# A change to a kernel

A Trainium2 kernel in Tile. Each change is traced through the code before it is run; then its result is given, and at the end why.

## The inputs

From the reference program:

~~~python
D_MODEL = 2048
BATCH = 1
SEQ = 512
DEPTH = 1
D_SSM = D_MODEL
SSM_HEAD_DIM = 64
N_SSM_HEADS = D_SSM // SSM_HEAD_DIM
SSM_GROUPS = 4
D_STATE = 128
CONV_WIDTH = 4
CONV_PAD = (2, 1)
CHUNK = 128
D_XBC = D_SSM + 2 * SSM_GROUPS * D_STATE
N_ATTN_HEADS = D_MODEL // 128
QK_NOPE_DIM = 128
QK_ROPE_DIM = 64
V_HEAD_DIM = 128
D_ATTN = N_ATTN_HEADS * V_HEAD_DIM
Q_LORA = 3 * D_MODEL // 8
KV_LORA = D_MODEL // 4
Q_BLOCK = 128
ROPE_THETA = 10000.0
EPS = 1e-6
D_IN = D_SSM + D_XBC + 2 * N_SSM_HEADS + Q_LORA + KV_LORA + QK_ROPE_DIM + D_ATTN + 2 * D_MODEL
kernel_name = "bidir_hybrid_ssd_mla_gated_merge"
_drawn_inputs = setup_inputs
def setup_inputs(seed: int = 0) -> dict:
    key = jax.random.key(seed)
    ks = jax.random.split(key, 24)
    f32 = jnp.float32
    def nrm(k, shape, fan_in):
        return jax.random.normal(k, shape, f32) * (fan_in ** -0.5)
    def gain(k, shape):
        return 1.0 + 0.02 * jax.random.normal(k, shape, f32)
    def a_log(k):
        return jnp.log(jax.random.uniform(k, (DEPTH, N_SSM_HEADS), f32, minval=1.0, maxval=16.0))
    def dt_bias(k):
        lo, hi = math.log(0.001), math.log(0.1)
        dt = jnp.exp(jax.random.uniform(k, (DEPTH, N_SSM_HEADS), f32) * (hi - lo) + lo)
        return dt + jnp.log(-jnp.expm1(-dt))
    x = jax.random.normal(ks[0], (BATCH, SEQ, D_MODEL), f32)
    offsets = jax.random.randint(ks[1], (BATCH, 1), 0, 4096, dtype=jnp.int32)
    positions = (jnp.arange(SEQ, dtype=jnp.int32)[None, :] + offsets).astype(jnp.int32)
    return {
        "x": x,
        "positions": positions,
        "norm_w": gain(ks[2], (DEPTH, D_MODEL)),
        "w_in": nrm(ks[3], (DEPTH, D_MODEL, D_IN), D_MODEL),
        "conv_w": nrm(ks[4], (DEPTH, CONV_WIDTH, D_XBC), CONV_WIDTH),
        "conv_b": 0.02 * jax.random.normal(ks[5], (DEPTH, D_XBC), f32),
        "a_log_fwd": a_log(ks[6]),
        "a_log_bwd": a_log(ks[7]),
        "dt_bias_fwd": dt_bias(ks[8]),
        "dt_bias_bwd": dt_bias(ks[9]),
        "d_skip": gain(ks[10], (DEPTH, N_SSM_HEADS)),
        "ssm_norm_w": gain(ks[11], (DEPTH, D_SSM)),
        "q_norm_w": gain(ks[12], (DEPTH, Q_LORA)),
        "w_uq": nrm(ks[13], (DEPTH, Q_LORA, N_ATTN_HEADS * (QK_NOPE_DIM + QK_ROPE_DIM)), Q_LORA),
        "kv_norm_w": gain(ks[14], (DEPTH, KV_LORA)),
        "w_ukv": nrm(ks[15], (DEPTH, KV_LORA, N_ATTN_HEADS * (QK_NOPE_DIM + V_HEAD_DIM)), KV_LORA),
        "w_proj_ssm": nrm(ks[16], (DEPTH, D_SSM, D_MODEL), D_SSM),
        "w_proj_attn": nrm(ks[17], (DEPTH, D_ATTN, D_MODEL), D_ATTN),
        "w_out": nrm(ks[18], (DEPTH, D_MODEL, D_MODEL), D_MODEL),
        "final_norm_w": gain(ks[19], (D_MODEL,)),
    }
def setup_inputs(seed=0):
    import zlib
    import numpy as np
    out = dict(_drawn_inputs(seed))
    spreads = {}
    factors = {'norm_w': 3.88,
     'conv_b': 29.896,
     'd_skip': 64.0,
     'ssm_norm_w': 49.088,
     'q_norm_w': 8.0,
     'w_uq': 2.819,
     'kv_norm_w': 8.0,
     'final_norm_w': 8.487}
    for name, (base, spread) in spreads.items():
        noise = np.random.default_rng([zlib.crc32(name.encode()), seed]).standard_normal(out[name].shape)
        drawn = base * np.exp(spread * noise) if base else spread * noise
        out[name] = __import__('jax').numpy.asarray(drawn.astype(out[name].dtype))
    for name, factor in factors.items():
        out[name] = (out[name] * factor).astype(out[name].dtype)
    return out
~~~

## The kernel

This version passes the check below. Parts that the changes do not touch are left out, as marked.

~~~python
import math
from collections import deque
import numpy as np
import concourse.bacc as bacc
import concourse.bass as bass
import concourse.tile as tile
from concourse import mybir
from concourse.bass_utils import run_bass_kernel_spmd
F32 = mybir.dt.float32
F32R = mybir.dt.float32r
I32 = mybir.dt.int32
AF = mybir.ActivationFunctionType
ALU = mybir.AluOpType
AX = mybir.AxisListType
P = 128
D = 2048
SEQ = 512
# ... lines 18 to 28 left out
C_SSM, C_XBC, C_DT, C_QA, C_KVA, C_KR, C_ZA, C_GS, C_GA = 0, 2048, 5120, 5184, 5952, 6464, 6528, 8576, 10624
# ... lines 30 to 34 left out
V_NORM, V_CW, V_CB, V_SN, V_QN, V_KN, V_DTB, V_ALOG = 0, 16, 112, 136, 152, 158, 162, 163
# ... lines 36 to 39 left out
def _split_const(v, bits):
    parts, rest = [], v
    for b in bits:
# ... lines 43 to 45 left out
        parts.append(part)
        rest -= part
    parts.append(float(np.float32(rest)))
    return parts
PI_PARTS = _split_const(TWO_PI, (11, 11))
MAGIC = 1.5 * 2.0 ** 23
AHEAD = 60
LOAD_AHEAD = 160
def build(tc, a):
# ... lines 55 to 57 left out
    def open_pool(name, bufs=1, side="left", **kw):
# ... lines 59 to 62 left out
    def close_pool(name):
        opened.pop(name).__exit__(None, None, None)
    manual = tc.manual_schedule(engines={mybir.EngineType.PE})
    manual.__enter__()
    cm_ps = tc.tile_pool(name="ps", bufs=1, space=bass.MemoryType.PSUM)
    ps = cm_ps.__enter__()
# ... lines 69 to 73 left out
    gp = open_pool("gp")
    wp = open_pool("wp")
# ... lines 76 to 85 left out
    xbc_d = [[scratch(f"xbc_d{g}_{i}") for i in range(6)] for g in range(GROUPS)]
    qkv_d = [scratch(f"qkv_d{i}") for i in range(10)]
    rq_d, rkv_d = scratch("rq_d"), scratch("rkv_d")
    zs_d, gs_d, ga_d, ms_d = ([[scratch(f"{n}{t}_{b}") for b in range(4)] for t in range(TT)]
# ... lines 90 to 92 left out
    h_d = {w: scratch(f"h_{w}", 2048) for w in ("x21", "S3")}
    OPS = ("x11", "x12", "x21", "x22", "S1", "S2", "S3", "S4")
    yn_d, o_d = ({w: scratch(f"{n}_{w}", 2048) for w in OPS} for n in ("yn", "o"))
# ... lines 96 to 105 left out
    def mm(n="mm"):
        return ps.tile([P, SEQ], F32, tag="mm", bufs=3, name=n)
    def pa(n="pa"):
        return ps.tile([P, SEQ], F32, tag="pa", bufs=2, name=n)
    def pb(n="pb"):
        return ps.tile([P, SEQ], F32, tag="pb", bufs=2, name=n)
    def pc(n="pc"):
        return ps.tile([P, SEQ], F32, tag="pc", bufs=1, name=n)
    ahead = [0]
    def wchunk(src, n):
        with tc.high_priority(offset=ahead[0]):
            raw = wp.tile([P, 1024], F32, tag="wraw", bufs=3, name="wraw")[:, :n]
            nc.sync.dma_start(raw, src)
            h = wp.tile([P, 1024], F32R, tag="wh", bufs=3, name="wh")[:, :n]
            l = wp.tile([P, 1024], F32R, tag="wl", bufs=3, name="wl")[:, :n]
            act.copy(h, raw)
            (dve if ahead[0] else pool).tensor_sub(l, raw, h.bitcast(F32))
        return h, l
    def mm3(out, wh, wl, xh, xl, start, stop):
        pe.matmul(out, wh, xh, start=start, stop=False)
        pe.matmul(out, wh, xl, start=False, stop=False)
        pe.matmul(out, wl, xh, start=False, stop=stop)
    def gemm(out, chunks, xh, xl):
        total = sum(c[2] for c in chunks)
        for src, k0, nk in chunks:
            h, l = wchunk(src, nk * P)
            for k in range(nk):
                mm3(out, h[:, k * P:(k + 1) * P], l[:, k * P:(k + 1) * P],
                    xh[:, k0 + k, :], xl[:, k0 + k, :], k0 + k == 0, k0 + k == total - 1)
# ... lines 135 to 153 left out
    for t in range(TT):
# ... lines 155 to 165 left out
        for i in range(2):
            cs = slice(i * D // 2, (i + 1) * D // 2)
            if t >= TT - 2 and i == 1:
                act.activation(xt[:, cs], xt[:, cs], AF.Copy, scale=r)
            else:
                dve.tensor_scalar_mul(xt[:, cs], xt[:, cs], r)
        xs_t.append(xt)
    tps = [mm(), mm(), mm(), pa(), pa(), pb(), pb(), pc()]
    def x_turn(k, t):
        pe.transpose(tps[k % 8][:, t * P:(t + 1) * P], xs_t[t][:, k * P:(k + 1) * P], ident)
    def x_out(k):
        nw = vec[:, V_NORM + k:V_NORM + k + 1]
        act.activation(h_h[:, k, :], tps[k % 8], AF.Copy, scale=nw)
# ... lines 179 to 185 left out
    for k in range(8):
        tps[k] = (mm, mm, mm, pa, pa, pb, pb, pc)[k]()
# ... lines 188 to 193 left out
    def in_gemm(tile_i, n="mm"):
        return gemm(mm(n), win(tile_i), h_h, h_l)
# ... lines 196 to 203 left out
    for _ in range(5):
# ... lines 205 to 208 left out
    ahead[0] = AHEAD
# ... lines 210 to 214 left out
    def dt_make(new):
# ... lines 216 to 220 left out
        tc.keep_in_program_order(act.activation(an, vec[0:64, V_ALOG:V_ALOG + 1], AF.Exp))
# ... lines 222 to 239 left out
    def dt_turn():
        tp = pb()
# ... lines 242 to 246 left out
    def dt_sums():
        sm = pa()
# ... lines 249 to 252 left out
        tot = pb()
# ... lines 254 to 257 left out
    def r_sum(sq, n, new):
        rp = pc("rp")
        pe.matmul(rp, ones, sq, start=True, stop=True)
        vv = new("vv")
        dve.tensor_scalar(vv, rp, 1.0 / n, EPS, ALU.mult, ALU.add)
        return small_rsqrt(vv, SEQ, new)
    class Fill:
        def __init__(self):
            self.q = deque()
            self.done = set()
        def add(self, key, gen):
            self.q.append((key, gen))
        def step(self):
            key, gen = self.q[0]
            try:
                return next(gen)
            except StopIteration:
                self.q.popleft()
# ... lines 276 to 283 stand in the diff
        def all(self):
            while self.q:
                self.step()
    def run(gen):
        for _ in gen:
            pass
    def gemm_steps(out, chunks, xh, xl):
        total = sum(c[2] for c in chunks)
        for src, k0, nk in chunks:
            h, l = wchunk(src, nk * P)
            for k in range(nk):
                mm3(out, h[:, k * P:(k + 1) * P], l[:, k * P:(k + 1) * P],
                    xh[:, k0 + k, :], xl[:, k0 + k, :], k0 + k == 0, k0 + k == total - 1)
                yield 3
    fill = Fill()
    def st(name):
        return gp.tile([P, SEQ], F32, tag="st", bufs=3, name=name)
    def conv_silu(pst, ch, o, new):
        w = lambda k: vec[:, V_CW + ch * CW + k:V_CW + ch * CW + k + 1]
        acc = new("cacc")
        act.activation(acc, pst, AF.Identity, bias=vec[:, V_CB + ch:V_CB + ch + 1], scale=w(2))
# ... lines 305 to 309 left out
    def xbc_gen(g, i, new):
        p_ = mm("xbc")
        yield from gemm_steps(p_, win(T_XBC + 6 * g + i), h_h, h_l)
        put(xbc_d[g][i], conv_silu(p_, (4 * g + i, 16 + g, 20 + g)[max(0, i - 3)], st("xbc"), new))
    def za_gen(i):
        p_ = mm("za")
        yield from gemm_steps(p_, win(T_ZA + i), h_h, h_l)
        g_ = st("za")
        act.activation(g_, p_, AF.Silu)
        put(za_d[i], g_)
    def qkv_gen(i, sq, new):
        p_ = mm("qkv")
        yield from gemm_steps(p_, win(T_QKV + i), h_h, h_l)
        g_ = st("qkv")
# ... lines 324 to 331 left out
    def split_into(hi_, lo_, raw, sign=1):
        if sign == 1:
            act.copy(hi_, raw)
            dve.tensor_sub(lo_, raw, hi_.bitcast(F32))
        else:
            act.activation(hi_, raw, AF.Copy, scale=-1.0)
            dve.scalar_tensor_tensor(lo_, raw, -1.0, hi_.bitcast(F32), ALU.mult, ALU.subtract)
    def view4(t):
        return t.rearrange("p (k t) -> p k t", k=4)
    def raw_load(src, q):
        t = wp.tile([P, 1024], F32, tag="wraw", bufs=3, name="xraw")
        nc.sync.dma_start(t, src[:, q * 1024:(q + 1) * 1024])
        return t
    class Ops:
        def __init__(self, src):
            self.src, self.raws, self.view = src, {}, {}
        def load(self, which):
            self.raws[which] = [raw_load(self.src[which], q) for q in range(2)]
        def split(self, which, op):
            for q, t in enumerate(self.raws.pop(which)):
                ks = slice(4 * q, 4 * q + 4)
                split_into(op[:, 0, ks], op[:, 1, ks], view4(t), -1 if which == "S2" else 1)
            self.view[which] = lambda s, j, i: op[:, s, j, i * P:(i + 1) * P]
    def w_load(t, w, cp, kh, cb, m):
        with tc.high_priority(offset=LOAD_AHEAD):
            nc.sync.dma_start(t, a[w][cp, kh, cb, m])
        return t
    def w_more(t, w, cp, kh, cb, m, ahead_=AHEAD):
        with tc.high_priority(offset=ahead_):
            pool.dma_start(t, a[w][cp, kh, cb, m], accum_op=ALU.add)
    def w_split(raw):
        with tc.high_priority(offset=AHEAD):
            h = wp.tile([P, 1024], F32R, tag="wh", bufs=3, name="wh")
            l = wp.tile([P, 1024], F32R, tag="wl", bufs=3, name="wl")
            split_into(h, l, raw)
        return h, l
    def w_tile(tag):
        with tc.high_priority(offset=LOAD_AHEAD):
            if tag == "w":
                return wp.tile([P, 1024], F32, tag="wraw", bufs=3, name="wraw")
            return cols.tile([P, 1024], F32, tag=tag, bufs=4, name=tag)
    def sum_tile(tag):
        if tag == "kk" or tag == "u" and kk:
            return kk.tile([P, SEQ], F32, tag="kk", bufs=2, name=tag)
        return part_.tile([P, SEQ], F32, tag=tag, bufs=2, name=tag)
    def evict(banks, tag):
        out = []
        with tc.high_priority(offset=AHEAD):
            for b in banks:
                out.append(sum_tile(tag))
                act.copy(out[-1], b)
        return out
    later = deque()
    def after(n, f):
        later.append([n, f])
    def product_done():
        for e in later:
# ... lines 389 to 401 stand in the diff
            if extra:
                extra(m, raw)
            if pre and m == 2:
                pre()
            for i in range(2):
                for jj in range(2):
                    j = 2 * m + jj
                    xh, xl = op(0, j, i), op(1, j, i)
                    wh, wl = (t[:, jj * 512:(jj + 1) * 512] for t in (h, l))
                    pe.matmul(bs[i], xh, wh, start=(j == 0), stop=False)
# ... lines 412 to 419 stand in the diff
        def __init__(self, w, ops, r, done, fetch=None, hooks=None):
            self.w, self.ops, self.r, self.done = w, ops, r, done
            self.fetch, self.hooks = fetch or (lambda t, b: None), hooks or {}
        def hook(self, cp, name):
            for f in self.hooks.get((cp, name), ()):
                f()
        def op(self, which):
            return self.ops.view[which]
        def pre(self, t0, b):
            return lambda: [self.fetch(t0 + i, b) for i in range(2)]
        def minus_r(self, out, x, y):
            (dve.tensor_sub if self.r == 1 else dve.tensor_add)(out, x, y)
        def r_sum(self, out, x, y):
            if self.r == 1:
                dve.tensor_add(out, x, y)
            else:
                dve.scalar_tensor_tensor(out, x, -1.0, y, ALU.mult, ALU.subtract)
        def first(self, cp, name):
            return product(name, self.op("x11"), lambda m: w_load(w_tile("w"), self.w, cp, 0, 0, m))
        def second(self, cp, p1, out, extra=None, name="P2"):
            C = yield from product(name, self.op("x12"), lambda m: w_load(w_tile("w"), self.w, cp, 1, 0, m), extra,
                                   self.pre(0, 2 * cp))
            for i in range(2):
                o = out(i)
                (dve.tensor_add if self.r == 1 else dve.tensor_sub)(o, p1[i], C[i])
                self.done(i, 2 * cp, o)
        def head(self):
            a = evict((yield from self.first(0, "P1")), "p1")
# ... lines 448 to 469 stand in the diff
                with tc.high_priority(offset=AHEAD):
                    dve.tensor_add(raw, raw, Y[m])
# ... lines 472 to 494 stand in the diff
            A = yield from product("P7", self.op("S3"), lambda m: Y[m], None, self.pre(2, 2 * cp + 1))
            for i in range(2):
                self.minus_r(p5[i], p5[i], A[i])
                self.done(2 + i, 2 * cp + 1, p5[i])
                dve.tensor_add(u[i], u[i], A[i])
            self.hook(cp, "P7")
            A = yield from product("P4", self.op("x22"), lambda m: X[m], None, self.pre(2, 2 * cp))
            for i in range(2):
                self.r_sum(u[i], u[i], A[i])
                self.done(2 + i, 2 * cp, u[i])
            self.hook(cp, "P4")
    h_ops = Ops(h_d)
# ... lines 507 to 509 left out
    s_op = {w: so.tile([P, 2, 8, 256], F32R, name=w) for w in ("S1", "S2", "S4")}
    def h_sums(q):
# ... lines 512 to 520 left out
        x21, x22 = whole("x21", 1, 0), whole("x22", 1, 1)
        put(h_d["x21"][:, cs], x21)
        dve.tensor_sub(x22, x21, x22)
        keep("S1", x22)
        x11 = whole("x11", 0, 0)
        s3 = sxq("s3")
        dve.tensor_sub(s3, x11, x21)
        put(h_d["S3"][:, cs], s3)
        dve.tensor_sub(x11, x22, x11)
        keep("S2", x11)
        x12 = whole("x12", 0, 1)
        dve.tensor_add(x12, x12, x11)
        keep("S4", x12)
    for i in range(6):
        run(xbc_gen(0, (4, 5, 0, 1, 2, 3)[i], sxt))
        if i in (1, 3):
            h_sums(i // 2)
    dt_make(sxd)
    close_pool("sx")
    def h_part(which, t0, q):
# ... lines 541 to 549 stand in the diff
        h_ops.view[w] = lambda s, j, i, k0=k0, t0=t0: (h_h, h_l)[s][:, k0 + j, t0 + i * P:t0 + (i + 1) * P]
    wx = open_pool("wx", reuse_waits="tile")
    cols = part_ = wx
    for tag, n, w in (("X", 4, 1024), ("p1", 2, SEQ), ("p5", 2, SEQ), ("u", 2, SEQ), ("pad", 2, SEQ), ("Y", 4, 1024)):
        for _ in range(n):
            wx.tile([P, w], F32, tag=tag, bufs=n, name=f"{tag}_place")
    kk = None
    def gate(f, dst):
        def done(t, b, o):
            act.activation(o, o, f)
            put(dst[t][b], o)
        return done
    def h_back():
        h_ops.raws["x21"] = []
        for q in range(2):
            t = w_tile("Y")
            nc.sync.dma_start(t, h_d["x21"][:, q * 1024:(q + 1) * 1024])
# ... lines 567 to 572 stand in the diff
            run(p_.pair(cp))
    close_pool("wx")
    close_pool("so")
    sp = open_pool("sp", reuse_waits="tile")
    scn = sp.tile([P, 2 * SEQ], F32, name="scn")
    act.dma_start(scn, a["scn"])
    scan_f, scan_b = scn[:, :SEQ], scn[:, SEQ:]
    dsk = sp.tile([P, P], F32, name="dsk")[:, :NH]
# ... lines 581 to 603 left out
    def add_fill(kind, n):
        for _ in range(n):
            if kind == "za":
                fill.add("za", za_gen(za_left.pop(0)))
            else:
                i = qkv_left.pop(0)
                fill.add("qkv", qkv_gen(i, sq_q if i < 6 else sq_kv, tmp2))
    def rsqrt1(v):
        return small_rsqrt(v, 1, lambda n: hi.tile([P, 1], F32, tag={"rt": "mx", "rr": "nm"}[n], bufs=4, name=n))
    def y_norm(c, g, y):
        z = st("z")
        nc.sync.dma_start(z, zs_d[c][g])
        dve.tensor_mul(y, y, z)
# ... lines 617 to 623 stand in the diff
            pe.transpose(tp[:, i * P:(i + 1) * P], y[:, i * P:(i + 1) * P], ident)
        for i in range(4):
            k = 4 * g + i
            act.activation(y[:, i * P:(i + 1) * P], tp[:, i * P:(i + 1) * P], AF.Copy,
                           scale=vec[:, V_SN + k:V_SN + k + 1] if g < 2 else vneg[:, k - 8:k - 7])
        d = yn_d[f"x{c // 2 + 1}{g // 2 + 1}"].rearrange("p (k t) -> p k t", k=8)
        put(d[:, 4 * (g % 2):4 * (g % 2) + 4, c % 2 * P:(c % 2 + 1) * P], y.rearrange("p (k t) -> p k t", k=4))
    turns = deque()
    def ssd_group(g):
# ... lines 633 to 641 left out
        def transposed(src):
            tp = pb()
# ... lines 644 to 651 left out
            def f():
                tp = transposed(xs)
                act.copy(xT[:, :, ct * P:(ct + 1) * P], tp.rearrange("p (c k) -> p c k", c=TT))
            return f
        if g:
            fill.until(("xbc", g))
        nc.sync.dma_start(BT, xbc_d[g][4])
        nc.sync.dma_start(CT, xbc_d[g][5])
        xss = []
        for ct in range(4):
            xss.append(tmp2("xs"))
            nc.sync.dma_start(xss[ct], xbc_d[g][ct])
        act.copy(c_h, CT)
        pool.tensor_sub(c_l, CT, c_h.bitcast(F32))
        if g + 1 < GROUPS:
            for i in range(6):
# ... lines 668 to 679 stand in the diff
            dt_sums()
        post_b()
        for ct in range(4):
            post_x(ct, xss[ct])()
        gap()
        yo = sw.tile([P, TT, SEQ], F32, tag="yo", name="yo")
        yoh = yo.rearrange("p c (h k) -> p c h k", h=HPG)
        S = [None, None]
# ... lines 688 to 695 left out
        def state(dd, c, xw):
            loc = pa("loc")
            mm3(loc, b_h[:, c, :], b_l[:, c, :], xw[0], xw[1], True, True)
            if S[dd] is None:
                S[dd] = sw.tile([P, HPG, 64], F32, tag=f"S{dd}", name=f"S{dd}")
                dve.tensor_copy(flat(S[dd]), loc)
            else:
                s_ = S[dd]
                dve.tensor_mul(s_, s_, bc_heads(dec[:, c, dd * NH + g * HPG:dd * NH + (g + 1) * HPG], 64))
                dve.tensor_add(flat(s_), flat(s_), loc)
# ... lines 706 to 710 left out
        def offdiag(dd, c, s_):
            off = pa("off")
            cs = slice(c * P, (c + 1) * P)
            mm3(off, c_h[:, cs], c_l[:, cs], s_[0], s_[1], True, True)
# ... lines 715 to 720 left out
        for i in range(3):
# ... lines 722 to 725 left out
            if turns:
                y_turn(*turns.popleft())
# ... lines 728 to 731 left out
        def cb_make(c):
            cs = slice(c * P, (c + 1) * P)
            cb = pb("cb")
# ... lines 735 to 740 left out
        def seg_make(c, q):
            h0 = g * HPG + q * 4
            sums = []
            for dd, mask in ((0, scan_f), (1, scan_b)):
# ... lines 745 to 747 left out
                sums.append(tmp2("sum"))
# ... lines 749 to 761 left out
        def diag(c, q, G):
            if q == 0:
                ybs[c] = pc("yb")
# ... lines 765 to 768 left out
            if q == 1:
# ... lines 770 to 772 left out
                turns.append((c, g, y))
        last = None
        for c in range(TT):
            cb_make(c)
            for q in range(2):
                G = seg_make(c, q)
                gap()
                if q == 0 and turns:
                    y_turn(*turns.popleft())
# ... lines 782 to 786 left out
        y_turn(*turns.popleft())
        diag(*last)
        if g == 2:
            put(rkv_d, r_sum(sq_kv, KL, tmp2))
        if g == 1:
            put(rq_d, r_sum(sq_q, QL, tmp2))
# ... lines 793 to 795 left out
    fill.run(60)
    y_turn(*turns.popleft())
# ... lines 798 to 810 left out
    def compressed(i0, n, r_d, vcol, xh, xl):
        R = aw.tile([P, SEQ], F32, tag="R", bufs=2, name="R")
        nc.sync.dma_start(R, r_d)
        for i in range(n):
            raw = aw.tile([P, SEQ], F32, tag="raw", bufs=6, name="raw")
            nc.sync.dma_start(raw, qkv_d[i0 + i])
            w = vec[:, vcol + i:vcol + i + 1]
            dve.scalar_tensor_tensor(raw, raw, w, R, ALU.mult, ALU.mult)
# ... lines 819 to 825 stand in the diff
    dve.tensor_copy(ang, posi)
    dve.tensor_scalar_mul(ang, ang, cst[:, K_INV:K_INV + 1])
    dve.tensor_scalar(nn, ang, 1.0 / TWO_PI, MAGIC, ALU.mult, ALU.add)
    dve.tensor_scalar(nn, nn, -MAGIC, None, ALU.add)
    dve.tensor_scalar(nh_, nn, 2.0 ** -11, MAGIC, ALU.mult, ALU.add)
    dve.tensor_scalar(nh_, nh_, -MAGIC, 2.0 ** 11, ALU.add, ALU.mult)
    dve.tensor_sub(nl_, nn, nh_)
    c1, c2, c3 = PI_PARTS
    for q_, c_ in ((nh_, c1), (nl_, c1), (nh_, c2), (nl_, c2), (nn, c3)):
        dve.scalar_tensor_tensor(ang, q_, -c_, ang, ALU.mult, ALU.add)
    def wrap(t):
        dve.tensor_scalar(nn, t, math.pi, -TWO_PI, ALU.is_gt, ALU.mult)
        dve.tensor_add(t, t, nn)
        dve.tensor_scalar(nn, t, -math.pi, TWO_PI, ALU.is_lt, ALU.mult)
# ... lines 840 to 850 stand in the diff
        act.dma_start(k2[qd * 32:(qd + 1) * 32, :], kr_d[32:64, :])
    dve.tensor_mul(o1, k1, cosT)
    dve.tensor_mul(kt, k2, sinT)
    dve.tensor_sub(o1, o1, kt)
    dve.tensor_mul(o2, k2, cosT)
    dve.tensor_mul(kt, k1, sinT)
    dve.tensor_add(o2, o2, kt)
    for qd in range(4):
        r_ = slice(qd * 32, (qd + 1) * 32)
        act.copy(kra[r_, :], (o1, o2)[qd % 2][r_, :])
    pool.memset(krb.bitcast(F32), 0.0)
    for qd in range(2):
        r_ = slice(qd * 32, (qd + 1) * 32)
        dve.tensor_sub(krb[r_, :], (o1, o2)[qd][r_, :], kra[r_, :].bitcast(F32))
    fill.all()
    ahead[0] = AHEAD
    close_pool("aw")
    close_pool("hp")
    at = open_pool("at", side="right", reuse_waits="tile")
    qrs, vs, qks = {}, {}, {}
    def at_t(name):
        return at.tile([P, SEQ], F32, tag="t", bufs=8, name=name)
    def rope_gen(hg):
        t1 = mm("t1")
        yield from gemm_steps(t1, [(a["wur"][hg, 0], 0, 6)], cq_h, cq_l)
# ... lines 876 to 878 left out
        yield None
        t2 = mm("t2")
        yield from gemm_steps(t2, [(a["wur"][hg, 1], 0, 6)], cq_h, cq_l)
        q2, qa = at_t("q2"), at_t("qa")
        dve.tensor_mul(qa, t2, sinT)
        dve.tensor_mul(q2, t2, cosT)
# ... lines 885 to 887 left out
        for j, s_ in enumerate((q1, q2)):
            act.copy(qr[:, j, :], s_)
            dve.tensor_sub(qr[:, 2 + j, :], s_, qr[:, j, :].bitcast(F32))
        qrs[hg] = qr
        yield None
    def v_gen(hg):
# ... lines 894 to 896 left out
        for i in range(2):
            wh, wl = wchunk(a["wv"][hg, i], 1024)
            for t2 in range(2):
                vp = mm("vp")
                for t in (2 * t2, 2 * t2 + 1):
                    o = vp[:, (t % 2) * 256:(t % 2 + 1) * 256]
                    tk = slice(t * P, (t + 1) * P)
                    for k in range(4):
                        s_ = slice(k * 256, (k + 1) * 256)
                        pe.matmul(o, ckv_h[:, k, tk], wh[:, s_], start=(k == 0), stop=False)
                        pe.matmul(o, ckv_h[:, k, tk], wl[:, s_], start=False, stop=False)
                        pe.matmul(o, ckv_l[:, k, tk], wh[:, s_], start=False, stop=(k == 3))
                        yield 1.5
                vv = vp.rearrange("p (t c) -> p t c", t=2)
                sl = (slice(None), slice(2 * t2, 2 * t2 + 2), slice(i * 256, (i + 1) * 256))
                act.copy(v_h[sl], vv)
                dve.tensor_sub(v_l[sl], vv, v_h[sl].bitcast(F32))
            yield None
    def qk_gen(hd):
        qp = mm("qp")
        yield from gemm_steps(qp, [(a["wun"][hd], 0, 6)], cq_h, cq_l)
# ... lines 918 to 920 left out
        kp = mm("kp")
        yield from gemm_steps(kp, [(a["wk"][hd], 0, 4)], ckv_h, ckv_l)
# ... lines 923 to 932 left out
    def chain(*gens):
        for g_ in gens:
            yield from g_
    def part(gen):
        for n in gen:
            if n is None:
                return
            yield n
    rv = chain(rope_gen(0), v_gen(0))
    for i in range(4):
        fill.add("rv", part(rv))
    fill.add(("qk", 0), qk_gen(0))
    for hd in range(1, AH):
        fill.add(("qk", hd), qk_gen(hd))
        if hd % 4 == 1 and hd < 12:
            rv = chain(rope_gen(hd // 4 + 1), v_gen(hd // 4 + 1))
        if hd < 12 and hd % 4:
            for _ in range(2 if hd % 4 == 3 else 1):
                fill.add(("rv", hd), part(rv))
    fill.until(("qk", 0))
    fill.run(15)
    heads = {}
    def scores(hd, t):
        qh, ql, kh, kl, stack, zt = qks[hd]
        tk = slice(t * P, (t + 1) * P)
        s = pa("s")
# ... lines 959 to 964 left out
        dve.tensor_reduce(mx, s, AX.X, ALU.max)
        dve.tensor_scalar_mul(nm, mx, -SCALE)
        pr = at_t("pr")
        act.activation(pr, s, AF.Exp, bias=nm, scale=SCALE, accum_out=sm_)
# ... lines 969 to 971 left out
    def trans(hd, t):
        tk = slice(t * P, (t + 1) * P)
        pt_h, pt_l, prs = heads[hd]
        tp = pb()
# ... lines 976 to 980 left out
    def pv(hd, bank=pc):
        pt_h, pt_l, _ = heads.pop(hd)
        v_h, v_l = vs[hd // 4]
        zt = qks.pop(hd)[5]
# ... lines 985 to 995 left out
    def sums(src, cs):
        def cp(d, s_):
            return lambda: pool.dma_start(src[d][:, cs], src[s_][:, cs])
        def add(d, s_):
            return lambda: pool.dma_start(src[d][:, cs], src[s_][:, cs], accum_op=ALU.add, max_dma_last_dim=2048)
        return [(cp("S3", "x11"), cp("S1", "x21")), (add("S3", "x21"), add("S1", "x22")), (cp("S2", "S3"),),
                (add("S2", "x22"),), (cp("S4", "S2"),), (add("S4", "x12"),)]
    for step in sums(yn_d, slice(0, 2048)):
        for f in step:
            f()
    xa = xb = None
    def slot(which):
        op_pool, tag, n = (xa, "opa", 2) if which in ("x11", "x12") else (xb, "opb", 5)
        return op_pool.tile([P, 2, 8, 256], F32R, tag=tag, bufs=n, name=f"{which}_")
    y_ops, o_ops = Ops(yn_d), Ops(o_d)
    def L(ops, w):
        return lambda: ops.load(w)
# ... lines 1013 to 1020 stand in the diff
        nc.sync.dma_start(fetched[t, b], ga_d[t][b])
        fetched["m", t, b] = sum_tile("ms")
        nc.sync.dma_start(fetched["m", t, b], ms_d[t][b])
    def done_ps(t, b, o):
        dve.tensor_mul(o, o, fetched.pop((t, b)))
        nc.sync.dma_start(ms_d[t][b], o)
    def done_pa(t, b, o):
        dve.tensor_mul(o, o, fetched.pop((t, b)))
        dve.tensor_add(o, o, fetched.pop(("m", t, b)))
        def turn():
# ... lines 1031 to 1033 left out
            if b < 2:
                o_ = st("turned")
# ... lines 1036 to 1041 left out
        after(1, turn)
    m_raw, mg = {}, {}
    def m_load(b):
        return lambda: m_raw.update({b: [raw_load(m_d[b], q) for q in range(2)]})
    def m_split(b):
        def f():
            t = mg[b] = xb.tile([P, 2, 4, SEQ], F32R, tag="opb", bufs=5, name="m")
            for q, r_ in enumerate(m_raw.pop(b)):
                split_into(t[:, 0, 2 * q:2 * q + 2], t[:, 1, 2 * q:2 * q + 2], r_.rearrange("p (k t) -> p k t", k=2))
# ... lines 1051 to 1057 stand in the diff
        for i in range(2):
            tt = 2 * len(big) + i
            act.dma_start(t[:, i], a["x"][tt * P:(tt + 1) * P, :])
        big.append(t)
# ... lines 1062 to 1073 stand in the diff
        (1, "P3"): [m_split(0), m_load(1)], (1, "P7"): [m_split(1)]})
    for hd in range(AH):
        pt_h = at.tile([P, TT, SEQ], F32R, tag="pt_h", bufs=2, name="pt_h")
        pt_l = at.tile([P, TT, SEQ], F32R, tag="pt_l", bufs=2, name="pt_l")
        heads[hd] = (pt_h, pt_l, {})
        fill.until(("qk", hd))
        unit = 3 if hd < 12 else 2 if hd < AH - 1 else 7
        early = unit if hd < AH - 1 else 0
        scores(hd, 0)
        if hd:
            fill.run(early)
            trans(hd - 1, 3)
        fill.run(2 * early)
        scores(hd, 1)
        fill.run(3 * early)
        if hd:
            pv(hd - 1)
        if hd == 12:
            for step in sums(o_d, slice(0, 1024)):
                for f in step:
# ... lines 1094 to 1096 left out
        fill.run(3 * unit)
        trans(hd, 1)
        fill.run(2 * unit)
        scores(hd, 3)
        fill.run(3 * unit)
        trans(hd, 2)
        fill.run(3 * unit)
        if hd == AH - 2:
            fill.all()
            close_pool("ap")
            xa = part_ = open_pool("xa", reuse_waits="tile")
            for w in ("x11", "x12"):
                y_ops.load(w)
                y_ops.split(w, slot(w))
            kk = kp_
            fill.add("head", wps.head())
    fill.run(12)
    trans(AH - 1, 3)
    fill.run(24)
# ... lines 1116 to 1128 stand in the diff
    for cg in range(4):
        fw.append(xa.tile([P, SEQ], F32, tag=("p1", "p5")[cg // 2], bufs=2, name=f"fw{cg}"))
        act.dma_start(fw[cg], a["fnw"][:, cg * SEQ:(cg + 1) * SEQ].broadcast_to([P, SEQ]))
    ssf = few(16).rearrange("p (t b) -> p t b", t=TT)
    last_w = {}
    def xo(t, cg):
        return big[t // 2][:, t % 2, cg * SEQ:(cg + 1) * SEQ]
    def out_chunk(acc, t, kc, h, l, start, stop):
        tk = slice(t * P, (t + 1) * P)
        for k in range(2):
            kk_ = kc * 2 + k
            mh, ml = (mg[kk_ // 4][:, s_, kk_ % 4, tk] for s_ in range(2))
# ... lines 1141 to 1144 left out
    def w_out(cg, kc):
        return w_split(w_load(w_tile("w"), "wo", cg // 2, kc // 4, cg % 2, kc % 4))
    def out_add(cg, t, acc):
        o = xo(t, cg)
        dve.tensor_add(o, o, acc)
        scr = st("scr")
# ... lines 1151 to 1153 left out
    def last_load(i):
        raw = w_load(w_tile("w"), "wo", 1, i // 4, 1, i % 4)
        if i < 2:
            if i == 0:
                last_w["op"] = xb.tile([P, 2, 2, 1024], F32R, tag="opb", bufs=5, name="keep")
            h, l = (last_w["op"][:, i, s_] for s_ in range(2))
        else:
            h, l = (xb.tile([P, 1024], F32R, tag=tag, bufs=4, name="keep") for tag in "XY")
        split_into(h, l, raw)
        last_w[i] = (h, l)
    ORDER = (0, 1, 2, 3, 6, 7, 4, 5)
    for cg in range(3):
        accs = [pa("f"), pa("f"), pb("f"), pb("f")] if cg == 1 else [mm("f"), mm("f"), mm("f"), pc("f")]
        for n, kc in enumerate(ORDER):
            h, l = w_out(cg, kc)
# ... lines 1169 to 1175 stand in the diff
        for t in range(TT):
            out_add(cg, t, accs[t])
    def finish(t):
        v = few(1)
        dve.tensor_reduce(v, ssf[:, t, :], AX.X, ALU.add)
        dve.tensor_scalar(v, v, 1.0 / D, EPS, ALU.mult, ALU.add)
        r = rsqrt1(v)
        for cg in (3, 0, 1, 2):
# ... lines 1184 to 1188 left out
            else:
                act.activation(o, o, AF.Copy, scale=r)
# ... lines 1191 to 1193 left out
    for t, acc in enumerate([pa("f"), pa("f"), pb("f"), pb("f")]):
# ... lines 1195 to 1199 left out
    close_pool("xb")
    close_pool("xa")
    close_pool("kp_")
    close_pool("wp")
# ... lines 1204 to 1208 left out
def layout(inp):
    c = np.ascontiguousarray
    w = inp["w_in"][0]
    cols = [np.arange(C_DT, C_DT + 64), np.arange(C_KR, C_KR + 64)]
    for g in range(GROUPS):
        cols.append(np.arange(C_XBC + g * 512, C_XBC + (g + 1) * 512))
        cols.append(np.arange(C_XBC + D + g * P, C_XBC + D + (g + 1) * P))
        cols.append(np.arange(C_XBC + D + 512 + g * P, C_XBC + D + 512 + (g + 1) * P))
    cols.append(np.arange(C_QA, C_QA + QL))
    cols.append(np.arange(C_KVA, C_KVA + KL))
    cols.append(np.arange(C_ZA, C_ZA + D))
    wi = c(w[:, np.concatenate(cols)].reshape(2, 8, P, N_TILES, P).transpose(3, 0, 2, 1, 4))
# ... lines 1221 to 1240 left out
        np.eye(P, dtype=f), np.ones((P, P), f), (i[:, None] <= i).astype(f), (i[:, None] >= i).astype(f),
# ... lines 1242 to 1244 left out
    return {
# ... lines 1246 to 1248 left out
        "wps": blocks(inp["w_proj_ssm"][0]), "wpa": blocks(inp["w_proj_attn"][0]), "wo": blocks(inp["w_out"][0]),
# ... lines 1250 to 1261 left out
~~~

## The check

Each version is built for the chip and then run in the instruction-level simulator with its race detector on. The run must end, and the outputs must be finite and agree with the reference within bounds. A version can fail by a data race, a semaphore race, a deadlock, NaN or inf, wrong values, a read of memory that it has not written, or a refusal by the build. The simulator fills memory that was never written with NaN and refuses most reads of bytes that still belong to an earlier tile. Tile gives a tile its slot at its first write; tiles of one tag take their slots in the order in which the code first writes them, while other ready work may be reordered; a deadlock over slots is found when the kernel is built. The race detector takes semaphore waits and drains, with what follows from them, as order. Queue order serves between TensorE's matmuls and transposes, except in the row-tile case below; on another engine it does not order a compute instruction's write after an earlier compute instruction's read, whatever the distance. It also counts as data races, when nothing orders them, two engines on one PSUM bank and 32-partition quadrant, reads included; two matmuls from different row tiles of one tiling mode into one bank and quadrant; and two Pool instructions in which different Q7 cores both read or both write the same 16 partitions, the cores being counted from each operand's start partition. A wait on an engine's compute instruction covers its earlier compute instructions. Most reads of SBUF or PSUM bytes last written under another tensor's name are refused, padding included.

## Change 1, to the kernel above

~~~diff
--- before.py
+++ after.py
@@ -276,8 +276,10 @@
                 self.done.add(key)
                 return 0
         def run(self, n):
-            while n > 0 and self.q:
-                n -= self.step()
+            got = 0
+            while n > got and self.q:
+                got += self.step()
+            return got
         def until(self, key):
             while key not in self.done:
                 self.step()
@@ -389,13 +391,14 @@
             e[0] -= 1
         while later and later[0][0] <= 0:
             later.popleft()[1]()
-    SETS = {"P1": (mm, mm), "P5": (pb, pb), "P6": (pa, pa), "P2": (mm, pc), "P3": (mm, mm), "P7": (pb, pb),
-            "P4": (mm, pc), "P1b": (pa, pa), "P2b": (mm, mm)}
-    before_ = deque(["P1", "P1"])
+    SETS = ((mm, mm), (mm, pc), (pa, pa), (pb, pb))
+    used = deque([0, 0, 3])
     def turn_bank(i):
-        return SETS[before_[0]][i]("turn")
+        return SETS[used[1]][i]("turn")
     def product(name, op, chunk, extra=None, pre=None):
-        bs = [b(name) for b in SETS[name]]
+        used.append((used[-1] + 1) % 4)
+        used.popleft()
+        bs = [b(name) for b in SETS[used[-1]]]
         for m in range(4):
             raw = chunk(m)
             h, l = w_split(raw)
@@ -412,8 +415,6 @@
                     pe.matmul(bs[i], xh, wl, start=False, stop=False)
                     pe.matmul(bs[i], xl, wh, start=False, stop=(j == 7))
             yield 12
-        before_.append(name)
-        before_.popleft()
         product_done()
         return bs
     class Strassen:
@@ -448,22 +449,63 @@
             yield from self.second(0, a, lambda i: sum_tile("p5"))
             b = evict((yield from self.first(1, "P1b")), "kk")
             self.p1 = (a, b)
-            yield from self.second(1, b, lambda i: sum_tile("p5"), None, "P2b")
-        def pair(self, cp, headed=False):
+        def head_end(self):
+            return self.second(1, self.p1[1], lambda i: sum_tile("ms"), None, "P2b")
+        def late(self, cp, between=None):
+            w, p1, X, Y = self.w, self.p1[cp], [], []
+            def c3(m):
+                Y.append(w_load(w_tile("Y"), w, cp, 1, 1, m))
+                X.append(w_load(w_tile("X"), w, cp, 0, 0, m))
+                return Y[m]
+            def t2(m, raw):
+                with tc.high_priority(offset=AHEAD):
+                    dve.tensor_add(X[m], X[m], raw)
+                Y[m] = w_load(w_tile("Y"), w, cp, 0, 0, m)
+                w_more(Y[m], w, cp, 0, 1, m)
+            def t4(m, raw):
+                r_ = w_load(w_tile("w"), w, cp, 1, 0, m)
+                with tc.high_priority(offset=AHEAD):
+                    dve.tensor_add(X[m], X[m], r_)
+            b3 = evict((yield from product("P3", self.op("S4"), c3, lambda m, raw: w_more(raw, w, cp, 0, 1, m))), "p5")
+            self.hook(cp, "P3")
+            if between:
+                yield from between()
+                self.hook(cp, "P2b")
+            b7 = evict((yield from product("P7", self.op("S3"), lambda m: Y[m], t2)), "ms")
+            self.hook(cp, "P7")
+            A = yield from product("P6", self.op("S2"), lambda m: X[m], t4, self.pre(2, 2 * cp))
+            for i in range(2):
+                dve.tensor_add(p1[i], p1[i], A[i])
+                dve.tensor_add(b7[i], b7[i], p1[i])
+                self.minus_r(b3[i], b3[i], p1[i])
+            self.hook(cp, "P6")
+            A = yield from product("P4", self.op("x22"), lambda m: X[m])
+            for i in range(2):
+                self.r_sum(p1[i], b7[i], A[i])
+                self.done(2 + i, 2 * cp, p1[i])
+            self.hook(cp, "P4")
+            def both():
+                self.pre(0, 2 * cp + 1)()
+                room = wp.tile([P, 1024], F32, tag="wraw", bufs=3, name="gates")
+                for i in range(2):
+                    self.fetch(2 + i, 2 * cp + 1, room[:, i * SEQ:(i + 1) * SEQ])
+            A = yield from product("P5", self.op("S1"), lambda m: Y[m], None, both)
+            for i in range(2):
+                self.r_sum(b3[i], b3[i], A[i])
+                self.done(i, 2 * cp + 1, b3[i])
+            for i in range(2):
+                self.minus_r(b7[i], A[i], b7[i])
+                self.done(2 + i, 2 * cp + 1, b7[i])
+            self.hook(cp, "P5")
+        def pair(self, cp):
             w = self.w
             X, Y = [], []
-            if not headed:
-                def c1(m):
-                    X.append(w_load(w_tile("X"), w, cp, 0, 0, m))
-                    return X[m]
-                p1 = evict((yield from product("P1", self.op("x11"), c1, lambda m, raw: w_more(raw, w, cp, 0, 1, m))), "p1")
-                self.hook(cp, "P1")
-            else:
-                p1 = self.p1[cp]
+            def c1(m):
+                X.append(w_load(w_tile("X"), w, cp, 0, 0, m))
+                return X[m]
+            p1 = evict((yield from product("P1", self.op("x11"), c1, lambda m, raw: w_more(raw, w, cp, 0, 1, m))), "p1")
+            self.hook(cp, "P1")
             def c5(m):
-                if headed:
-                    X.append(w_load(w_tile("X"), w, cp, 0, 0, m))
-                    w_more(X[m], w, cp, 0, 1, m, LOAD_AHEAD)
                 Y.append(w_load(w_tile("Y"), w, cp, 1, 1, m))
                 return X[m]
             def t2(m, raw):
@@ -472,23 +514,20 @@
             def t4(m, raw):
                 with tc.high_priority(offset=AHEAD):
                     dve.tensor_add(X[m], X[m], raw)
-            def t4_alone(m, raw):
-                t4(m, w_load(w_tile("w"), w, cp, 1, 0, m))
             p5 = evict((yield from product("P5", self.op("S1"), c5, t2)), "p5")
             self.hook(cp, "P5")
-            A = yield from product("P6", self.op("S2"), lambda m: X[m], t4_alone if headed else None)
-            u = p1 if headed else [sum_tile("u") for _ in range(2)]
+            A = yield from product("P6", self.op("S2"), lambda m: X[m])
+            u = [sum_tile("u") for _ in range(2)]
             for i in range(2):
                 dve.tensor_add(u[i], p1[i], A[i])
                 self.minus_r(p5[i], p5[i], u[i])
             self.hook(cp, "P6")
-            if not headed:
-                yield from self.second(cp, p1, lambda i: p1[i], t4)
-                self.hook(cp, "P2")
+            yield from self.second(cp, p1, lambda i: p1[i], t4)
+            self.hook(cp, "P2")
             B = yield from product("P3", self.op("S4"), lambda m: Y[m], lambda m, raw: w_more(raw, w, cp, 0, 1, m),
                                    self.pre(0, 2 * cp + 1))
             for i in range(2):
-                o = sum_tile("ms" if headed else "p1")
+                o = sum_tile("p1")
                 self.r_sum(o, p5[i], B[i])
                 self.done(i, 2 * cp + 1, o)
             self.hook(cp, "P3")
@@ -541,9 +580,6 @@
         t = h_ops.raws[which][q]
         h, l = part_of(1, 0, q)
         split_into(h, l, view4(t))
-    h_ops.load("S3")
-    for q in range(2):
-        h_part("S3", 256, q)
     for w in s_op:
         h_ops.view[w] = lambda s, j, i, w=w: s_op[w][:, s, j, i * P:(i + 1) * P]
     for w, k0, t0 in (("x11", 0, 0), ("x12", 8, 0), ("x22", 8, 256), ("S3", 0, 256)):
@@ -567,6 +603,8 @@
             h_ops.raws["x21"].append(t)
     gates = [Strassen(*g_) for g_ in (("wz", h_ops, 1, gate(AF.Silu, zs_d)), ("wgs", h_ops, 1, gate(AF.Sigmoid, gs_d)),
                                       ("wga", h_ops, 1, gate(AF.Sigmoid, ga_d)))]
+    gates[0].hooks = {(0, "P1"): [lambda: h_ops.load("S3")],
+                      (0, "P5"): [lambda: [h_part("S3", 256, q) for q in range(2)]]}
     gates[2].hooks = {(1, "P7"): [h_back, lambda: [h_part("x21", 256, q) for q in range(2)]]}
     for p_ in gates:
         for cp in range(2):
@@ -617,7 +655,7 @@
         s_ = ssz[:, 4 * c + g:4 * c + g + 1]
         act.activation(z, y, AF.Square, accum_out=s_)
         dve.tensor_scalar(s_, s_, 1.0 / 512, EPS, ALU.mult, ALU.add)
-        dve.tensor_scalar_mul(y, y, rsqrt1(s_))
+        act.activation(y, y, AF.Copy, scale=rsqrt1(s_))
     def y_turn(c, g, y):
         tp = pb("turn")
         for i in range(4):
@@ -668,12 +706,12 @@
                 fill.add(("xbc", g + 1) if i == 5 else "xbc", xbc_gen(g + 1, i, tmp2))
         for kind, n in ((("qkv", 4),), (("qkv", 4),), (("qkv", 2), ("za", 1)), (("za", 10),))[g]:
             add_fill(kind, n)
-        left = [(10 * 48, 10 * 48, 9 * 48, 10 * 48)[g], 18]
+        total = (10 * 48, 10 * 48, 9 * 48, 10 * 48)[g]
+        shares = [0.7] * 2 + [0.8] * 6 + [1.25] * 10
+        left = [0, total * 1.0 / sum(shares)]
         def gap():
-            n = left[0] // left[1]
-            left[0] -= n
-            left[1] -= 1
-            fill.run(n)
+            left[0] += shares.pop(0) * left[1]
+            left[0] -= fill.run(left[0])
         gap()
         if g == 0:
             dt_turn()
@@ -819,7 +857,9 @@
             act.copy(xh[:, i, :], raw)
             dve.tensor_sub(xl[:, i, :], raw, xh[:, i, :].bitcast(F32))
     compressed(0, 6, rq_d, V_QN, cq_h, cq_l)
+    fill.run(48)
     compressed(6, 4, rkv_d, V_KN, ckv_h, ckv_l)
+    fill.run(36)
     posi = aw.tile([P, SEQ], I32, tag="a", bufs=6, name="posi")
     act.dma_start(posi, a["pos"].broadcast_to([P, SEQ]))
     ang, ang2, nn, nh_, nl_ = (aw.tile([P, SEQ], F32, tag="a", bufs=6, name=n) for n in ("ang", "ang2", "nn", "nh_", "nl_"))
@@ -840,11 +880,13 @@
         dve.tensor_add(t, t, nn)
         lim = float(np.nextafter(np.float32(math.pi), np.float32(0)))
         dve.tensor_scalar(t, t, lim, -lim, ALU.min, ALU.max)
+    fill.run(36)
     dve.tensor_scalar(ang2, ang, math.pi / 2, None, ALU.add)
     wrap(ang)
     act.activation(sinT, ang, AF.Sin)
     wrap(ang2)
     act.activation(cosT, ang2, AF.Sin)
+    fill.run(48)
     k1, k2, o1, o2, kt = (aw.tile([P, SEQ], F32, tag="a", bufs=6, name=n) for n in ("k1", "k2", "o1", "o2", "kt"))
     for qd in range(4):
         act.dma_start(k1[qd * 32:(qd + 1) * 32, :], kr_d[0:32, :])
@@ -1013,8 +1055,8 @@
     def C(ops, w):
         return lambda: ops.split(w, slot(w))
     fetched = {}
-    def fetch_ps(t, b):
-        fetched[t, b] = st("gate")
+    def fetch_ps(t, b, room=None):
+        fetched[t, b] = st("gate") if room is None else room
         nc.sync.dma_start(fetched[t, b], gs_d[t][b])
     def fetch_pa(t, b):
         fetched[t, b] = st("gate")
@@ -1051,7 +1093,7 @@
         return f
     o_half = sums(o_d, slice(1024, 2048))
     def o_sums(n):
-        return lambda: [f() for f in o_half[n]]
+        return lambda: [tc.keep_in_program_order(f()) for f in o_half[n]]
     big = []
     def residual():
         t = xa.tile([P, 2, D], F32, tag="opa", bufs=2, name="big")
@@ -1062,12 +1104,12 @@
     def m_room(b):
         mg[b] = xb.tile([P, 2, 4, SEQ], F32R, tag="opb", bufs=5, name="m")
     wps = Strassen("wps", y_ops, -1, done_ps, fetch_ps, {
-        (0, "P5"): [C(y_ops, "S4"), L(y_ops, "S3"), o_sums(0)], (0, "P6"): [C(y_ops, "S3"), L(y_ops, "x22"), o_sums(1)],
-        (0, "P3"): [C(y_ops, "x22"), L(o_ops, "x11"), o_sums(2)],
-        (0, "P7"): [C(o_ops, "x11"), L(o_ops, "x12"), o_sums(3)], (0, "P4"): [C(o_ops, "x12"), o_sums(4)],
-        (1, "P5"): [L(o_ops, "S1"), o_sums(5)], (1, "P6"): [C(o_ops, "S1"), L(o_ops, "S2")],
-        (1, "P3"): [C(o_ops, "S2"), L(o_ops, "S4")], (1, "P7"): [C(o_ops, "S4"), L(o_ops, "S3")],
-        (1, "P4"): [C(o_ops, "S3"), L(o_ops, "x22")]})
+        (0, "P3"): [L(y_ops, "S2"), C(y_ops, "S2")], (0, "P2b"): [L(y_ops, "x22"), C(y_ops, "x22")],
+        (0, "P7"): [L(y_ops, "S1"), C(y_ops, "S1"), o_sums(0)], (0, "P6"): [L(o_ops, "x11"), o_sums(1)],
+        (0, "P4"): [C(o_ops, "x11"), L(o_ops, "x12"), o_sums(2)], (0, "P5"): [C(o_ops, "x12"), o_sums(3)],
+        (1, "P3"): [L(o_ops, "S1"), o_sums(4)], (1, "P7"): [C(o_ops, "S1"), L(o_ops, "S2"), o_sums(5)],
+        (1, "P6"): [C(o_ops, "S2"), L(o_ops, "S4")], (1, "P4"): [C(o_ops, "S4"), L(o_ops, "S3")],
+        (1, "P5"): [C(o_ops, "S3"), L(o_ops, "x22")]})
     wpa = Strassen("wpa", o_ops, -1, done_pa, fetch_pa, {
         (0, "P1"): [C(o_ops, "x22")],
         (1, "P1"): [residual], (1, "P6"): [lambda: m_room(2), lambda: m_room(3)], (1, "P2"): [residual, m_load(0)],
@@ -1116,13 +1158,16 @@
     pv(AH - 1, pb)
     close_pool("at")
     xb = cols = open_pool("xb", side="right", reuse_waits="tile")
-    for w in ("S1", "S2"):
-        y_ops.load(w)
-        y_ops.split(w, slot(w))
-    L(y_ops, "S4")()
+    xb.tile([P, 2, 8, 256], F32R, tag="opb", bufs=5, name="place")
+    for w in ("S4", "S3"):
+        y_ops.raws[w] = [cols.tile([P, 1024], F32, tag="X", bufs=4, name="xraw") for q in range(2)]
+        for q in range(2):
+            nc.sync.dma_start(y_ops.raws[w][q], yn_d[w][:, q * 1024:(q + 1) * 1024])
+    C(y_ops, "S4")()
     fill.all()
-    run(wps.pair(0, True))
-    run(wps.pair(1, True))
+    C(y_ops, "S3")()
+    run(wps.late(0, wps.head_end))
+    run(wps.late(1))
     run(wpa.pair(0))
     run(wpa.pair(1))
     fw = []
@@ -1169,7 +1214,6 @@
             for t in range(TT):
                 out_chunk(accs[t], t, kc, h, l, n == 0, n == 7)
             if cg == 0 and n == 1:
-                before_[0] = "P5"
                 product_done()
             if cg == 2 and n < 6:
                 last_load(n)
~~~

### Trace

1. Hunks in order.
- `Fill.run` counts up and returns the amount run.
- `SETS` becomes four bank pairs taken in rotation through `used = deque([0, 0, 3])`; `turn_bank` reads `used[1]`; `product` no longer picks banks by name. PSUM tags mm (3), pa (2), pb (2), pc (1).
- `head` loses its P2b; new `head_end` and `late`; `pair` loses `headed`. Tags X, Y, p1, p5, ms, kk, wraw, st.
- The S3 load moves into gate hooks.
- `y_norm` scales on ScalarE; `gap` shares become weighted.
- Four `fill.run` calls are added in the rotary set-up.
- `fetch_ps` gains `room`; `o_sums` keeps program order.
- `wps` hooks are reordered; an opb `place` tile is added; S4 and S3 are loaded through X tiles.
- `before_[0] = "P5"` before the last `product_done()` is removed.

2. `Fill.run`: with n=21 and steps of 12, the old form goes 21, 9, -3, two steps; the new one goes 12, 24, two steps. A `StopIteration` counts 0 in both. In `gap`, `left[0] -= fill.run(left[0])` carries the excess into the next share. There are 2+6+10=18 shares, and the old `left` also counted 18 gaps. Only pacing changes.

3. Is the algebra of `late` that of the old headed `pair`, with r=-1? Old: X=w00+w01 for P5, T2=X+w11 for P6, T4=T2+w10 for P4, Y=w11 for P3, Y+w01 for P7. New: Y=w11 for P3, then `w_more(raw, w, cp, 0, 1, m)` gives w11+w01 for P7. `t2` adds that to X=w00, giving T2, and reloads Y as w00+w01 for P5. `t4` adds w10. Outputs: `p1 = -(P7+u)-P4` with u=P1+P6; `b3 = -(P3+u)-P5`; `b7 = P5+P7+u`. The old code gave the same three sums. The values agree.

4. Operand slots. opb takes S4, S3, S2, x22, S1: five of five. The second set arrives at (1,P7) into S4's slot, whose last use is P3; (1,P6) into S3's, last used by P7; (1,P4) into S2's; (1,P5) into x22's; wpa's P1 hook into S1's. Each old operand's last product precedes the replacement. opa: the y operand x12 is last read in P2b, inside `late(0)`, and o's x12 is split at (0,P5). That holds.

5. Gate tiles. P6's `pre` takes two st tiles, used up after P4; `both` takes two more plus one wraw `room`. At (0,P4) the x12 raws hold two wraw slots, so `room` is the third of three, and P5's chunks are Y tiles, which need no wraw. `done` reads `room` before the P5 hook's split frees the rest. No cycle here.

6. The PSUM rotation needs its counter. `product` appends `(used[-1] + 1) % 4`, and `used[-1]` starts at 3, so product number n (from 0) takes set n mod 4: 0=(mm,mm), 1=(mm,pc), 2=(pa,pa), 3=(pb,pb). The printed products before the head are three gates, two pairs each, seven products a pair (P1, P5, P6, P2, P3, P7, P4): 42, numbers 0 to 41. The unseen lines cannot touch `used`, since it is new in this diff. The head therefore gets P1 = 42 → (pa,pa), P2 = 43 → (pb,pb), P1b = 44 → (mm,mm). The old names gave P1 (mm,mm), P2 (mm,pc), P1b (pa,pa).

7. Does that meet attention, which runs between the head's steps? The head is added at the end of hd=14. At hd=15, `unit` is 7 and `early` is 0, so nothing of the head runs before `fill.run(3 * unit)`.
- `fill.run(21)`: P1 m=0 and m=1, with both pa slots taken.
- `trans(15, 1)` takes a pb slot, which is later freed by its readers.
- `fill.run(14)`: P1 m=2 and m=3.
- `scores(15, 3)` takes `pa("s")`. P1's four chunks are all already issued, and `evict` is ScalarE work that does not depend on this score, so the slot can be freed even though the code writes `evict` later. This one closes.
- `fill.run(21)`: P1 ends, `evict` is traced, `second(0, ...)` opens P2 with `bs = [pb, pb]`, and m=0 and m=1 are issued. Two yields of 12 stop the run.
- `trans(15, 2)`: `tp = pb()`.

8. At that point both pb slots belong to P2. Its banks accumulate until `stop=(j == 7)`, at m=3, and `second` reads them only afterwards. Chunks m=2 and m=3 come from the following `fill.run(3 * unit)`, after `trans(15, 2)` in TensorE's code order. TensorE is under `tc.manual_schedule(engines={mybir.EngineType.PE})`, so its instructions keep the written order. The transposes wait for a pb slot; the slot waits for P2's later matmuls; those stand behind the transposes on the same engine. That is a closed cycle. The old P2 on (mm,pc) left pb to `trans`.

9. Does the removed `before_[0] = "P5"` give an independent check of the starting value? Products continue: head 42 to 44; `late(0)` P3, P2b, P7, P6, P4, P5 are 45 to 50; `late(1)` has five, 51 to 55; wpa has fourteen, 56 to 69. At the last `product_done()`, `used[1]` is number 68, set 0: (mm,mm). But for cg=0 `accs` is `[mm("f"), mm("f"), mm("f"), pc("f")]`, all open from n=0 to n=7, and the call comes at n=1. The turns left by wpa's P4 through `after(1, turn)` would ask for mm while all three are held by accumulations whose later matmuls follow in TensorE order. That is a second cycle of the same kind; the removed line used to steer these turns to pb. Lines of `turn` are left out, but its banks come from `turn_bank`, as the removed override shows.

10. Remaining places.
- `act.activation(y, y, AF.Copy, scale=rsqrt1(s_))` takes a per-partition [P, 1] scale in SBUF, which ScalarE accepts as a pointer operand, as the Trainium skill states for ScalarE activation.
- S3's load at gate 0's P1 hook and its split at (0,P5) both precede P7, its first reader. `h_part` writes the bytes under `h_h` and `h_l`.
- In the X-tile loads, `nc.sync.dma_start` writes each tile before `split` reads it, and `split` pops the list by name.
- The `place` tile is never written, so it takes no slot.
- The added `fill.run` calls in the rotary part only advance queued generators whose tiles already exist.

11. Weighing. Arithmetic, operand rotation and gate buffers hold. The bank rotation starts at a phase that hands the head's P2 the two pb banks `trans` needs midway, and later hands the last turns the mm banks held by `accs`. The first cycle is met in the last attention head on every schedule that keeps TensorE's written order, and a deadlock over slots is found when the kernel is built. The remaining doubt is the product count in unprinted lines, and the two independent conflicts at this phase make that unlikely to help. The forecast is a deadlock.

Verdict before the run: it deadlocks (chance of passing: 5 in 100).

### Result

The version deadlocked.

~~~text
DeadlockException: Deadlock detected!
Tile gate_13237 (needed by I-13238, InstDMACopy from kernel.py::1060) is waiting for a slot of tag 'st' of pool 'gp' (bufs=3); all of that tag's slots are held by gate_12925, gate_12927, gate_13235.
Tile pb_12912 (needed by I-12913, InstMatmult from kernel.py::1019) is waiting for a slot of tag 'pb' (without tag= or offset=, a tile's tag is its name) of pool 'ps' (bufs=2); all of that tag's slots are held by P2_12874, P2_12875.
Tile wh_12996 (needed by I-12998, InstTensorCopy from kernel.py::336) is waiting for a slot of tag 'wh' (without tag= or offset=, a tile's tag is its name) of pool 'wp' (bufs=3); all of that tag's slots are held by wh_12921, wh_12943, wh_12971.
Tile xraw_13182 (needed by I-13183, InstDMACopy from kernel.py::345) is waiting for a slot of tag 'wraw' of pool 'wp' (bufs=3); all of that tag's slots are held by wraw_12994, wraw_13012, wraw_13065.
If the tiles on a line above must be live at the same time, raise bufs= for their tag or give some of them another tag.
  line 1302, in kernel: with tile.TileContext(nc) as tc:
~~~

## Trying a fix

Steps 6 to 8 found this: pb_12912 is the turn of `trans(15, 2)`, blocked by P2_12874 and P2_12875 on (pb,pb). The st, wh and wraw waits follow. Starting `used` two sets later puts P2 on (mm,pc) and moves step 9's turns to pa.

~~~diff
--- before.py
+++ after.py
@@ -393,5 +393,5 @@
             later.popleft()[1]()
     SETS = ((mm, mm), (mm, pc), (pa, pa), (pb, pb))
-    used = deque([0, 0, 3])
+    used = deque([0, 0, 1])
     def turn_bank(i):
         return SETS[used[1]][i]("turn")
~~~

The head's products 42, 43 and 44 now take (mm,mm), (mm,pc) and (pa,pa), as the old names did, so `trans` and `pv(AH - 1, pb)` keep pb. At the last `product_done()` `used[1]` gives (pa,pa), clear of `accs` on mm and pc. The risk lies in the gate and `late` products on shifted banks, and in a fault in the new buffers that this one hid. The rotation stays intact, so a pass is likely. Chance of passing: 85 in 100.

The patched version passed the check.

The run confirms that the new start removes the deadlock and that none of the other waits was a fault of its own; the patched version was not run on a chip. The patch cures the fault, adds no order and keeps the whole change. Its start still rests on the 42 earlier products. The cause calls the blocked tile that of `trans(15, 2)` as a fact. That is likely, since lines of the attention loop are left out.

## Why change 1 failed

The deciding rule is Tile's slot rule: a tile waits at its first write until a slot of its tag is free. TensorE keeps the written order under `tc.manual_schedule(engines={mybir.EngineType.PE})`, so a release that stands behind the waiting instruction on that engine never comes.

Before the change the banks were chosen by name. `"P2": (mm, pc)` kept `P2` off `pb` however many products had run before it.

On a chip. The build stops while the instructions are being ordered, so no program exists and nothing reaches a chip.

The trace in hindsight. The forecast was right, by the right cause. Steps 6 to 8 decided it.

Step 10 is false in "whose tiles already exist": generators claim tiles as they run, for instance `p_ = mm("za")` and those in `wchunk`. Nothing in the result hangs on it.

Step 7 rested on left-out lines of the attention loop for what runs before `fill.run(3 * unit)`; the printed ids fit its two chunks before `trans`.

Step 9's second cycle (product 68, set 0) recounts, but the build stopped with the first, and `turn` is partly left out. The patched version lacks it: with the start two sets later, product 68 takes set 2, `(pa, pa)`.

To carry over. When banks chosen by name become a rotating counter, count every earlier call to find the phase at each later use, and check the banks it gives against tiles that other code, interleaved in TensorE's fixed order, needs before that product ends.
